# A change to a kernel

A Trainium2 kernel in raw Bass. Each change is traced through the code before it is run; then its result is given, and at the end why.

## The inputs

From the reference program:

~~~python
D_MODEL = 1024
BATCH = 1
SEQ = 1024
DEPTH = 1
DEC_BATCH = 8
DEC_SEQ = 4
PAST_LEN = 8192
PAGE_SIZE = 128
HEAD_DIM = 128
MIX_WIDTH = D_MODEL // 2
N_HEADS = MIX_WIDTH // HEAD_DIM
N_BRANCH = 3
CONV_W = 4
D_FF = 4 * D_MODEL
CHUNK = 64
EPS = 1e-6
_SPLIT_SIZES = [MIX_WIDTH] * 4 + [N_HEADS] * 2 \
    + [MIX_WIDTH] * 4 + [N_HEADS] * 2 \
    + [MIX_WIDTH] * 4 \
    + [D_MODEL] * N_BRANCH
IN_COLS = sum(_SPLIT_SIZES)
kernel_name = "hybrid_mlstm_gdn_hgrn2_decode_step"
_drawn_inputs = setup_inputs
def setup_inputs(seed: int = 0) -> dict:
    key = jax.random.key(seed)
    ks = iter(jax.random.split(key, 32))
    def nrm(shape, s):
        return jax.random.normal(next(ks), shape, jnp.float32) * s
    W, H, Dh, D = MIX_WIDTH, N_HEADS, HEAD_DIM, D_MODEL
    dt = jnp.exp(jax.random.uniform(next(ks), (DEPTH, H), jnp.float32, math.log(1e-3), math.log(1e-1)))
    inp = {}
    inp['x_prompt'] = nrm((BATCH, SEQ, D), 1.0)
    inp['x_sample'] = nrm((DEC_BATCH, DEC_SEQ, D), 1.0)
    inp['state_mlstm_C'] = nrm((DEPTH, DEC_BATCH, H, Dh, Dh), 0.3)
    inp['state_mlstm_n'] = nrm((DEPTH, DEC_BATCH, H, Dh), 0.3)
    inp['state_mlstm_m'] = nrm((DEPTH, DEC_BATCH, H), 1.0)
    inp['state_gdn_S'] = nrm((DEPTH, DEC_BATCH, H, Dh, Dh), 0.3)
    inp['state_gdn_conv'] = nrm((DEPTH, DEC_BATCH, CONV_W - 1, 3 * W), 1.0)
    inp['state_hgrn_S'] = nrm((DEPTH, DEC_BATCH, H, Dh, Dh), 0.5)
    inp['norm1_w'] = 1.0 + nrm((DEPTH, D), 0.1)
    inp['w_in'] = nrm((DEPTH, D, IN_COLS), D ** -0.5)
    inp['ml_i_bias'] = nrm((DEPTH, H), 0.1)
    inp['ml_f_bias'] = jnp.linspace(3.0, 6.0, H, dtype=jnp.float32) + nrm((DEPTH, H), 0.1)
    inp['ml_norm_w'] = 1.0 + nrm((DEPTH, W), 0.1)
    inp['gd_conv_w'] = nrm((DEPTH, CONV_W, 3 * W), 0.5)
    inp['gd_A_log'] = jnp.log(jax.random.uniform(next(ks), (DEPTH, H), jnp.float32, 1.0, 16.0))
    inp['gd_dt_bias'] = dt + jnp.log(-jnp.expm1(-dt))
    inp['gd_norm_w'] = 1.0 + nrm((DEPTH, Dh), 0.1)
    inp['hg_lb_logits'] = nrm((DEPTH, W), 0.5)
    inp['hg_norm_w'] = 1.0 + nrm((DEPTH, W), 0.1)
    inp['w_branch'] = nrm((DEPTH, N_BRANCH, W, D), W ** -0.5)
    inp['w_out'] = nrm((DEPTH, D, D), D ** -0.5)
    inp['norm2_w'] = 1.0 + nrm((DEPTH, D), 0.1)
    inp['w_up'] = nrm((DEPTH, D, D_FF), D ** -0.5)
    inp['w_down'] = nrm((DEPTH, D_FF, D), 0.5 * D_FF ** -0.5)
    inp['final_norm_w'] = 1.0 + nrm((D,), 0.1)
    return inp
def setup_inputs(seed=0):
    import zlib
    import numpy as np
    out = dict(_drawn_inputs(seed))
    spreads = {}
    factors = {}
    for name, (base, spread) in spreads.items():
        noise = np.random.default_rng([zlib.crc32(name.encode()), seed]).standard_normal(out[name].shape)
        drawn = base * np.exp(spread * noise) if base else spread * noise
        out[name] = __import__('jax').numpy.asarray(drawn.astype(out[name].dtype))
    for name, factor in factors.items():
        out[name] = (out[name] * factor).astype(out[name].dtype)
    return out
~~~

## The kernel

This version passes the check below. Parts that the changes do not touch are left out, as marked.

~~~python
import math
from collections import namedtuple
from contextlib import ExitStack
import numpy as np
import concourse.bass as bass
from concourse import mybir
ALU = mybir.AluOpType
ACT = mybir.ActivationFunctionType
F32 = mybir.dt.float32
F32R = mybir.dt.float32r
P = 128
D_MODEL = 1024
SEQ = 1024
DEC_BATCH = 8
DEC_SEQ = 4
NS = DEC_BATCH * DEC_SEQ
T = SEQ + NS
# ... lines 18 to 22 left out
D_FF = 4 * D_MODEL
EPS = 1e-6
KT = D_MODEL // P
CH = 128
NCH = SEQ // CH
RP = H * NCH
TG = 3
GN = T // TG
NPIECE = 3
# ... lines 32 to 44 left out
OUT0 = MERGE0 + 24
FFN0 = OUT0 + KT
FB = 8
FT = D_FF // P // FB
# ... lines 49 to 54 left out
PC_N1, PC_N2, PC_NF, PC_MLN, PC_GDN, PC_HGN, PC_LB, PC_CONV = 0, 8, 16, 24, 28, 29, 33, 37
PC_ALL = PC_CONV + CONV_W * 12
CC_ID, CC_ONE, CC_NEGP, CC_NEGS, CC_LEV, CC_SEGP, CC_SEGS, CC_IND = 0, 128, 256, 384, 416, 1312, 1824, 1952
# ... lines 58 to 61 left out
def lin(const, step, i):
    return i * step + const
class Steps:
    def __init__(self, sem, names, credit=0):
        self.sem, self.names, self.credit, self.at = sem, names, credit, 0
    def step(self, name):
        assert self.names[self.at % len(self.names)] == name, (name, self.names[self.at % len(self.names)])
        self.at += 1
        return self.sem, 1
    def after(self, name, n=0, ahead=0):
        return self.sem, lin(self.names.index(name) + 1 + self.credit + len(self.names) * ahead, len(self.names), n)
    def all_of(self, n):
        return self.sem, lin(self.credit, len(self.names), n)
class Tile:
    def __init__(self, base, step=0, i=0):
        self.base, self.stride, self.i = base, step, i
    def next(self, k=1):
        return Tile(self.base + k, self.stride, self.i)
    @property
    def slot(self):
        return self.base % 2
    def number(self, times=1, plus=0):
        return lin(self.base * times + plus, self.stride * times, self.i)
    def uses(self, plus=0):
        return lin(self.base // 2 + plus, self.stride // 2, self.i)
    def bank(self, g):
        return (TG * self.base + g) % 2
    def bank_uses(self, g, plus=0):
        return lin((TG * self.base + g) // 2 + plus, TG * self.stride // 2, self.i)
def build(nc, xT, w_proj, w_half, w_full, par, con, rowpar, segrow, m0, conv0, st_ml, st_mn, st_gd, st_hg,
          yT, p_C, p_n, p_m, p_S, p_conv, p_H, s_C, s_n, s_m, s_S, s_conv, s_H):
    proj = nc.dram_tensor("proj", (NPROJ, P, T), F32, kind="Internal").ap()
# ... lines 94 to 96 left out
    yd = nc.dram_tensor("yd", (12, P, T), F32, kind="Internal").ap()
    with ExitStack() as ctx:
        def sb(name, shape, dt=F32):
# ... lines 100 to 106 stand in the diff
        cst = sb("cst", [P, CC_ALL])
        prm = sb("prm", [P, PC_ALL])
        tok = sb("tok", [P, 5, NCH + 1, H])
        tokc = sb("tokc", [P, 5, H])
        lbt = sb("lbt", [P, 7, H])
        ident, ones = cst[:, CC_ID:CC_ID + P], cst[:, CC_ONE:CC_ONE + P]
        arena_of = {}
        def arena(stack, name, shape, dt=F32):
# ... lines 115 to 125 stand in the diff
            r_row = arena(a, "r_row", [RP + H, 7, CH])
            r_tokens = arena(a, "r_tok", [RP + H, 3, CH])
            r_m = arena(a, "r_m", [RP + H, CH])
# ... lines 129 to 141 left out
            r_tok = {TOK_W: r_tokens[:, 0, :], TOK_EWS: r_tokens[:, 1, :], TOK_KD: r_tokens[:, 2, :], TOK_BETA: r_row[:, ROW_BETA, :],
                     TOK_NG: r_in[:, 3, :]}
# ... lines 144 to 149 stand in the diff
            u_o = arena(a, "u_o", [P, 2, T])
# ... lines 151 to 156 stand in the diff
            g_k = arena(a, "g_k", [P, N4])
            g_lf = arena(a, "g_lf", [P, N4])
# ... lines 159 to 175 left out
            g_bks = [g_x[:, 0:N4], g_dq[:, N4:2 * N4]]
            g_rrs = [g_rl, g_m[:, N4 // 2:N4 // 2 + CH]]
# ... lines 178 to 183 stand in the diff
            d_lt = arena(a, "d_lt", [P, N4])
            d_tt = arena(a, "d_tt", [P, N4])
# ... lines 186 to 193 left out
            arena(a, "d_gap1", [P, 10 * T + 64 - 9728 - N4])
# ... lines 195 to 214 left out
            arena(a, "d_gap2", [P, STATES_AT - (10 * T + 64 + 14 * N4 + 8 + 13 * C4s + 24)])
            d_Ss = arena(a, "d_Ss", [P, DEC_BATCH, H, HD])
            sx_lt, sx_tt, sx_at, sx_t, sx_x, sx_zs, sx_mt = [arena(a, f"sx_{n}", [P, C4s]) for n in ("lt", "tt", "at", "t", "x", "zs", "mt")]
            sx_vn, sx_vb, sx_kd = [arena(a, f"sx_{n}", [P, N4]) for n in ("vn", "vb", "kd")]
            GdBufs = namedtuple("GdBufs", "qk v z ze pb bc de db lt tt at t x zs mt vn vb kd r tokc")
# ... lines 220 to 225 stand in the diff
            b_l = arena(a, "b_l", [P, NCH, H, 32])
            b_e = arena(a, "b_e", [P, NCH, H, 32])
            b_u = arena(a, "b_u", [P, 256])
            arena(a, "b_gap1", [P, 17800 - 12672 - 256])
# ... lines 230 to 242 stand in the diff
            mx_h = arena(a, "mx_h", [P, 4 * H * NS])
            mx_bc = arena(a, "mx_bc", [P, 3 * H * NS])
# ... lines 245 to 248 left out
            m_Ns = arena(a, "m_Ns", [P, DEC_BATCH, H])
            m_vx = arena(a, "m_vx", [NS, 2 * DEC_BATCH * HD])
# ... lines 251 to 256 stand in the diff
            e_a = arena(a, "e_a", [P, T])
            e_b = arena(a, "e_b", [P, T])
# ... lines 259 to 264 stand in the diff
        x_ld = [sem(f"x_ld{k}") for k in range(KT)]
        w_loaded = [sem(f"w_loaded{s}") for s in range(2)]
        w_hi_made, w_lo_made, groups_done = sem("w_hi_made"), sem("w_lo_made"), sem("groups_done")
        bank_free = [sem(f"bank_free{b}") for b in range(2)]
        evacuated = sem("evacuated")
        stage_stored = [sem(f"stage_stored{s}") for s in range(2)]
        def steps(name, names, credit=0):
            return Steps(sem(name), names.split(), credit)
        def load_w(sp, t, src, kt=KT):
            if not (isinstance(t.i, int) and t.base < 2):
                sp.wait_ge(w_lo_made, t.number(plus=-1))
            sp.dma_start(w_raw[:, t.slot, 0:kt * P], src).then_inc(w_loaded[t.slot], 16)
        def load_f(sp, t, src, kt=KT):
            buf, loaded, _ = raw(t)
            sp.wait_ge(w_lo_made, t.number(plus=-2))
            sp.dma_start(buf[:, 0:kt * P], src).then_inc(loaded, 16)
# ... lines 281 to 287 stand in the diff
                act.wait_ge(groups_done, t.number(TG, -TG))
            buf, loaded, value = raw(t)
            act.wait_ge(loaded, value)
            nc.scalar.activation(w_hi[t.slot][:, 0:kt, :], buf[:, 0:kt * P].rearrange("p (k m) -> p k m", m=P),
                                 ACT.Copy).then_inc(w_hi_made, 1)
        def make_lo(pool, t, kt=KT):
            pool.wait_ge(w_hi_made, t.number(plus=1))
            nc.gpsimd.tensor_tensor(w_lo[t.slot][:, 0:kt, :], raw(t)[0][:, 0:kt * P].rearrange("p (k m) -> p k m", m=P),
                                    w_hi[t.slot][:, 0:kt, :].bitcast(F32), ALU.subtract).then_inc(w_lo_made, 1)
        def dense(pe, t, g, third, kt=KT, src=None, before=None, pieces=NPIECE):
            hi, lo = src or (xn_hi, xn_lo)
            b = t.bank(g)
            ks = range(kt) if third is None else range(kt * third // pieces, kt * (third + 1) // pieces)
            if ks[0] == 0:
                if g == 0:
                    pe.wait_ge(w_lo_made, t.number(plus=1))
                pe.wait_ge(bank_free[b], t.bank_uses(g, 1))
            cols = slice(g * GN, (g + 1) * GN)
            for k in ks:
                if before is not None:
                    before(g, k)
                last = None
                for n, (w, x) in enumerate(((w_hi, hi), (w_hi, lo), (w_lo, hi))):
                    last = nc.tensor.matmul(D[b][:, 0:GN], w[t.slot][:, k, :], x[:, k, cols],
                                            start=(k == 0 and n == 0), stop=(k == kt - 1 and n == 2))
                if k == kt - 1:
                    last.then_inc(groups_done, 1)
# ... lines 315 to 317 left out
        def evac_proj(act, t, g):
# ... lines 319 to 321 left out
            if g == 0 and not (isinstance(t.i, int) and t.base < 2):
                act.wait_ge(stage_stored[t.slot], lin(16 * stage_uses(t.base, t.slot), 8 * t.stride, t.i))
            act.wait_ge(groups_done, t.number(TG, g + 1))
            nc.scalar.activation(stage[:, t.slot, g * GN:(g + 1) * GN], D[t.bank(g)][:, 0:GN],
                                 ACT.Copy).then_inc(bank_free[t.bank(g)], 1)
            if g == TG - 1:
                act.wait_ge(bank_free[t.bank(2)], t.bank_uses(2, 2))
                act.wait_ge(bank_free[t.bank(1)], t.bank_uses(1, 2))
                at = GZ_TILE + 1 + t.base - LAST_Z if isinstance(t.i, int) and LAST_Z <= t.base < GD0 else t.number()
                act.dma_start(proj[at], stage[:, t.slot, :]).then_inc(stage_stored[t.slot], 16)
# ... lines 332 to 355 left out
        def evac_conv(act, t, g):
            c = t.base - CONV0
            buf = conv_in(c)
# ... lines 359 to 362 left out
            bank = D[t.bank(g)]
# ... lines 364 to 379 left out
        def conv_post(kind, eng, op, c):
# ... lines 381 to 383 left out
            def cols(g):
                return slice(g * GN, (g + 1) * GN)
# ... lines 386 to 569 left out
        class Filler:
# ... lines 571 to 581 left out
            def __call__(self):
                np_ = self.pieces
                total = self.n * TG * np_
# ... lines 585 to 644 left out
        def after_chunks(eng, n, of, out=None):
# ... lines 646 to 677 left out
        def hgrn_prep(kind, eng, n, ahead, part, sample):
# ... lines 679 to 780 left out
            if kind == "pool":
# ... lines 782 to 791 left out
                if part == 1:
# ... lines 793 to 803 left out
                    if sample:
                        g4 = "p (g c) -> p g c"
                        last = g_b[:, 0:C4].rearrange(g4, c=DEC_SEQ)[:, :, DEC_SEQ - 1:DEC_SEQ]
# ... lines 807 to 821 left out
        def hgrn(kind, eng, n, slot, sample, with_next=False):
# ... lines 823 to 1056 left out
        def rows(kind, eng, slot):
            last = CH - 1
# ... lines 1059 to 1070 left out
            if kind == "dve":
# ... lines 1072 to 1124 left out
                def ends(x):
# ... lines 1126 to 1254 left out
        def gdn(kind, eng, n, slot, sample, with_next=False, between=None):
# ... lines 1256 to 1633 left out
        def mlstm(kind, eng, n, slot, sample):
# ... lines 1635 to 1672 left out
            UB, ELW, EM = (hn(r_bc, k * C4) for k in range(3))
            if kind == "dve":
# ... lines 1675 to 1702 left out
                eng.tensor_tensor(tk(m_kt), tk(M[4]), tokc[0:N, TOK_EWS, :].unsqueeze(2).to_broadcast([N, H, HD]), ALU.mult).then_inc(*dve_.step("kt"))
# ... lines 1704 to 1717 left out
                if sample:
                    ends = r_bc[:, C4:2 * C4].rearrange("p (h b c) -> p b h c", b=DEC_BATCH, c=DEC_SEQ)[:, :, :, DEC_SEQ - 1]
# ... lines 1720 to 1727 left out
                else:
                    last = ELW[:, :, N - 1:N]
# ... lines 1730 to 1800 left out
            if kind == "pe":
# ... lines 1802 to 1848 left out
                else:
# ... lines 1850 to 1852 left out
                    for h in range(H):
                        i = eng.matmul(M[0][:, h:h + 1], tk(m_kt, h), ones[:, 0:1], start=True, stop=True)
# ... lines 1855 to 1857 left out
                i = eng.matmul(M[4][:, 0:C4], ones, m_sq[:, 0:C4], start=True, stop=True)
# ... lines 1859 to 1867 left out
                    slot()
        sums = " ".join(f"q{k}" for k in range(KT))
# ... lines 1870 to 1882 stand in the diff
                if kind == "act":
                    eng.wait_ge(*dve_.after(f"a{k - 2}"))
                    for g in range(TG):
                        cols = slice(g * GN, (g + 1) * GN)
                        ready(eng, k, (g,))
                        eng.activation(sqs[k % 2][:, cols], x[:, k, cols], ACT.Square).then_inc(*act_.step(f"q{k}{g}"))
                return
            if kind == "act":
                ready(eng, k)
                if k >= 2:
                    eng.wait_ge(*dve_.after(f"a{k - 2}"))
                eng.activation(sqs[k % 2], x[:, k, :], ACT.Square).then_inc(*act_.step(f"q{k}"))
            if kind == "dve":
                eng.wait_ge(*act_.after(f"q{k}"))
                if k == 0:
                    eng.tensor_copy(total, sqs[0]).then_inc(*dve_.step("a0"))
                else:
                    eng.wait_ge(*dve_.after(f"a{k - 1}"))
                    eng.tensor_tensor(total, total, sqs[k % 2], ALU.add).then_inc(*dve_.step(f"a{k}"))
        SQUARES = [(nsq[:, :], ntmp[:, :]), (stage[:, 0, :], stage[:, 1, :])]
        def first_sum(kind, eng, k):
            pair, (a, b) = k // 2, SQUARES[k // 2 % 2]
            if kind == "act":
                eng.wait_ge(x_ld[k], 16)
                if k >= 4:
                    eng.wait_ge(*nm_pe["1"].after(f"p{pair - 2}"))
                eng.activation((a, b)[k % 2], xin[:, k, :], ACT.Square).then_inc(*nm_act["1"].step(f"q{k}"))
            if kind == "dve" and k % 2:
                eng.wait_ge(*nm_act["1"].after(f"q{k}"))
                eng.tensor_tensor(a, a, b, ALU.add).then_inc(*nm_dve["1"].step(f"a{pair}"))
            if kind == "pe" and k % 2:
                eng.wait_ge(*nm_dve["1"].after(f"a{pair}"))
                for g in range(TG):
                    i = eng.matmul(M[g][:, 0:GN], ones, a[:, g * GN:(g + 1) * GN], start=k == 1, stop=k == KT - 1)
                    if k == KT - 1:
                        i.then_inc(*nm_pe["1"].step(f"s{g}"))
                if k < KT - 1:
                    i.then_inc(*nm_pe["1"].step(f"p{pair}"))
        LAG = 6
        PAIR = {(t, g): 2 * g + t for t in range(2) for g in range(TG)}
        def first_pair(kind, eng):
            banks = [[M[3], M[4], M[5]], [D[1], D[0], M[0]]]
            def evac(t, g):
                eng.wait_ge(groups_done, PAIR[t, g] + 1)
                b = Tile(t).bank(g)
                eng.activation(stage[:, t, g * GN:(g + 1) * GN], banks[t][g][:, 0:GN], ACT.Copy).then_inc(bank_free[b], 1)
            def store(t):
                eng.wait_ge(bank_free[0], 1 + 3)
# ... lines 1931 to 1933 left out
            if kind == "pe":
                for i in range(TG * KT + LAG):
                    for t, j in ((0, i), (1, i - LAG)):
# ... lines 1937 to 1948 left out
                        for n, (w, x) in enumerate(((w_hi, xn_hi), (w_hi, xn_lo), (w_lo, xn_hi))):
                            last = nc.tensor.matmul(banks[t][g][:, 0:GN], w[t][:, k, :], x[:, k, g * GN:(g + 1) * GN],
# ... lines 1951 to 1964 left out
        def norm_scale(kind, eng, which, x, total, rs, tmp, col, groups=range(TG)):
            act_, dve_, pe_ = nm_act[which], nm_dve[which], nm_pe[which]
            def cols(g):
                return slice(g * GN, (g + 1) * GN)
            def piece(i):
                return tmp[i % 2][:, cols(i // 2 % TG)]
            def root(g):
                eng.wait_ge(*pe_.after(f"s{g}"))
                eng.activation(rs[:, cols(g)], M[g][:, 0:GN], ACT.Ln, bias=EPS, scale=1.0 / D_MODEL).then_inc(*act_.step(f"l{g}"))
                eng.wait_ge(*act_.after(f"l{g}"))
                eng.activation(rs[:, cols(g)], rs[:, cols(g)], ACT.Exp, scale=-0.5).then_inc(*act_.step(f"r{g}"))
            if kind == "act":
                for g in range(1 if which == "1" else TG):
                    root(g)
                for i, (g, k) in enumerate(PIECES if which != "3" else ()):
# ... lines 1980 to 1982 left out
                    eng.activation(xn_hi[:, k, cols(g)], piece(i), ACT.Copy).then_inc(*act_.step(f"h{i}"))
            if kind == "dve" and which == "3":
                for g, k in PIECES:
                    if k == 0:
                        eng.wait_ge(*act_.after(f"r{g}"))
                    eng.scalar_tensor_tensor(x[:, k, cols(g)], x[:, k, cols(g)], prm[:, col + k:col + k + 1], rs[:, cols(g)], ALU.mult, ALU.mult).then_inc(*dve_.step(f"s{g}{k}"))
            elif kind == "dve":
                def low(i):
                    g, k = PIECES[i]
                    eng.wait_ge(*act_.after(f"h{i}"))
                    eng.tensor_tensor(xn_lo[:, k, cols(g)], piece(i), xn_hi[:, k, cols(g)].bitcast(F32), ALU.subtract).then_inc(*dve_.step(f"l{i}"))
                for i, (g, k) in enumerate(PIECES):
# ... lines 1995 to 1998 left out
                    eng.scalar_tensor_tensor(piece(i), x[:, k, cols(g)], prm[:, col + k:col + k + 1], rs[:, cols(g)], ALU.mult, ALU.mult).then_inc(*dve_.step(f"s{i}"))
# ... lines 2000 to 2002 left out
            if kind == "pe" and which == "3":
                eng.wait_ge(*dve_.after(f"a{KT - 2}"))
                for g in groups:
# ... lines 2006 to 2017 stand in the diff
        resid_ld = [sem(f"resid_ld{s}") for s in range(3)]
        f_loaded = [sem(f"f_loaded{s}") for s in range(3)]
        y_high, y_low = sem("y_high"), sem("y_low")
        gate_ld = [sem(f"gate_ld{s}") for s in range(2)]
        gate_sig, merged = sem("gate_sig"), sem("merged")
        mg_hi, mg_lo = sem("mg_hi"), sem("mg_lo")
        f_relu, f_sq, f_hi, f_lo, f_acc = sem("f_relu"), sem("f_sq"), sem("f_hi"), sem("f_lo"), sem("f_acc")
# ... lines 2025 to 2027 left out
        ybuf = [e_a[:, :], e_b[:, :]] + [e_3[:, k, :] for k in range(3)]
        def split_y(kind, eng, j):
            b, k, buf = ORDER[j // 4], j % 4, j % 5
            if kind == "sp":
# ... lines 2032 to 2037 left out
                if j >= 5:
                    eng.wait_ge(y_low, j - 4)
                eng.dma_start(ybuf[buf], yd[4 * b + k]).then_inc(y_ld[buf], 16)
            if kind == ("dve" if j < 4 else "act"):
                if j == 4 or j == 8:
                    eng.wait_ge(groups_done, TG * (NPROJ if j == 4 else MERGE0 + KT))
                eng.wait_ge(y_ld[buf], 16 * (j // 5 + 1))
                if j < 4:
                    eng.tensor_copy(Y_AT[b][0][:, k, :], ybuf[buf]).then_inc(y_high, 1)
                else:
                    eng.activation(Y_AT[b][0][:, k, :], ybuf[buf], ACT.Copy).then_inc(y_high, 1)
            if kind == "dve":
                eng.wait_ge(y_high, j + 1)
                eng.tensor_tensor(Y_AT[b][1][:, k, :], ybuf[buf], Y_AT[b][0][:, k, :].bitcast(F32), ALU.subtract).then_inc(y_low, 1)
        def split_merged(kind, eng, d):
            if kind == "act":
                eng.wait_ge(groups_done, TG * (MERGE0 + 16))
                eng.wait_ge(merged, TG * (16 + d + 1))
                eng.activation(xn_hi[:, d, :], acc[:, d, :], ACT.Copy).then_inc(mg_hi, 1)
            if kind == "dve":
                eng.wait_ge(mg_hi, d + 1)
                eng.tensor_tensor(xn_lo[:, d, :], acc[:, d, :], xn_hi[:, d, :].bitcast(F32), ALU.subtract).then_inc(mg_lo, 1)
# ... lines 2060 to 2086 left out
        def merge_pair(kind, eng, j0, i=0, next_kt=4):
            nb = j0 // KT
            b = ORDER[nb]
            for s in range(2):
# ... lines 2091 to 2093 left out
                if kind == "gates":
                    if j0:
                        eng.wait_ge(merged, lin(TG * (j0 + s - 1), 2 * TG, i))
                    eng.dma_start(stage[:, s, :], proj[lin(GATE_TILE + KT * b + j0 % KT + s, 2, i)], ).then_inc(gate_ld[s], 16)
                if kind == "act":
                    make_hi(eng, t.next(), next_kt if s == 1 else 4)
                    eng.wait_ge(gate_ld[s], lin(16 * (j0 // 2 + 1), 16, i))
                    eng.activation(stage[:, s, :], stage[:, s, :], ACT.Sigmoid).then_inc(gate_sig, 1)
                if kind == "pool":
                    make_lo(eng, t.next(), next_kt if s == 1 else 4)
                if kind == "pe":
                    for g in range(TG):
                        dense(eng, t, g, None, 4, Y_AT[b])
                if kind == "dve":
                    eng.wait_ge(gate_sig, lin(j0 + s + 1, 2, i))
                    for g in range(TG):
                        cols = slice(g * GN, (g + 1) * GN)
                        eng.wait_ge(groups_done, t.number(TG, g + 1))
                        if nb == 0:
                            if j0 + s + g == 0:
                                eng.wait_ge(states_out, 16 * 3)
                            eng.tensor_tensor(acc[:, j0 % KT + s, cols], D[t.bank(g)][:, 0:GN], stage[:, s, cols], ALU.mult).then_inc(bank_free[t.bank(g)], 1)
                            eng.wait_ge(bank_free[t.bank(g)], t.bank_uses(g, 2))
                            eng.sem_inc(merged, 1)
                            continue
                        eng.tensor_tensor(e_c[:, cols], D[t.bank(g)][:, 0:GN], stage[:, s, cols], ALU.mult).then_inc(bank_free[t.bank(g)], 1)
                        eng.wait_ge(bank_free[t.bank(g)], t.bank_uses(g, 2))
                        if j0 + s + g:
                            eng.wait_ge(merged, lin(TG * (j0 + s) + g, 2 * TG, i))
                        a = acc[:, bass.ds(d, 1), cols].squeeze(1)
                        eng.tensor_tensor(a, a, e_c[:, cols], ALU.add).then_inc(merged, 1)
        def read_out(eng, t, groups=range(TG)):
            for g in groups:
                eng.wait_ge(bank_free[t.bank(g)], t.bank_uses(g, 2))
# ... lines 2128 to 2141 stand in the diff
            if kind == "pe":
                for g in range(TG):
                    dense(eng, t, g, None, before=(lambda g, k: eng.wait_ge(mg_lo, k + 1)) if d == 0 else None)
            if kind == "dve":
                eng.wait_ge(resid_ld[d % 3], 16 * (d // 3 + 1))
# ... lines 2147 to 2158 stand in the diff
                more = not (last and m == FT + KT - 1)
                blk_groups = TG * FT
                if kind == "sp":
                    if m < FT:
                        load_f(eng, t, w_full[lin(KT + m, FT, i)])
                    else:
                        load_f(eng, t, w_half[lin(24 + m - FT, KT, i)], FT)
                if kind == "pool" and more:
                    make_lo(eng, t.next(), nkt)
                if kind == "act" and more:
                    make_hi(eng, t.next(), nkt)
# ... lines 2170 to 2212 stand in the diff
            return x.rearrange("b h k v -> k (b h) v")
        def flat_bh(x):
# ... lines 2215 to 2227 left out
        def mix_program(kind, eng):
# ... lines 2229 to 2235 left out
            for name, mixer, first, slots, slots_s, tiles_s in mixers:
# ... lines 2237 to 2302 left out
        def _(sp):
# ... lines 2304 to 2395 left out
            out(of_state(s_C), flat_bh(m_Cs), states_out)
            stored_all(sp, NPROJ)
# ... lines 2398 to 2405 stand in the diff
                if k % 2:
                    cols = slice(g * GN, (g + 1) * GN)
                    sp.wait_ge(*nm_dve["3"].after(f"s{g}{k}"))
                    sp.dma_start(yT[k - 1:k + 1, :, cols].rearrange("k p t -> p k t"), acc[:, k - 1:k + 1, cols]).then_inc(y_st, 16)
            sp.wait_ge(y_st, 16 * TG * KT // 2)
        @block.gpsimd
        def _(pool):
# ... lines 2413 to 2426 left out
            with pool.Fori(0, FB - 1) as i:
                ffn_block("pool", pool, i, False)
            ffn_block("pool", pool, FB - 1, True)
        @block.scalar
        def _(act):
            for b in range(2):
                act.sem_inc(bank_free[b], 1)
            act.preload_act_table_set("natural_log_exp_and_others")
            act.wait_ge(*lb_dve.after("d"))
            act.activation(lbt[:, 1, :], lbt[:, 0, :], ACT.Exp).then_inc(*lb_act.step("e"))
            act.wait_ge(*lb_dve.after("om"))
            act.activation(lbt[:, 6, :], lbt[:, 5, :], ACT.Ln).then_inc(*lb_act.step("ln"))
            for k in range(KT):
                if k == KT - 2:
                    make_hi(act, Tile(0))
                first_sum("act", act, k)
            make_hi(act, Tile(1))
            norm_scale("act", act, "1", xin, stage[:, 0, :], nrs[:, :], (nsq[:, :], ntmp[:, :]), PC_N1)
            mix_program("act", act)
            merge_all("act", act)
# ... lines 2447 to 2457 stand in the diff
            logits = prm[:, PC_LB:PC_LB + H]
            dve.tensor_tensor(lbt[:, 0, :], logits, logits, ALU.subtract).then_inc(*lb_dve.step("d"))
# ... lines 2460 to 2464 left out
            dve.tensor_tensor(lbt[:, 4, :], lbt[:, 3, :], lbt[:, 3, :], ALU.subtract).then_inc(*lb_dve.step("lb"))
# ... lines 2466 to 2471 left out
            norm_scale("dve", dve, "1", xin, stage[:, 0, :], nrs[:, :], (nsq[:, :], ntmp[:, :]), PC_N1)
            mix_program("dve", dve)
# ... lines 2474 to 2485 stand in the diff
            for k in range(KT):
                first_sum("pe", pe, k)
            mix_program("pe", pe)
# ... lines 2489 to 2499 stand in the diff
    c = np.zeros((P, CC_ALL), np.float32)
    c[:, CC_ID:CC_ID + P] = s == t
# ... lines 2502 to 2586 left out
~~~

## The check

Each version is built for the chip and then run in the instruction-level simulator with its race detector on. The run must end, and the outputs must be finite and agree with the reference within bounds. A version can fail by a data race, a semaphore race, a deadlock, NaN or inf, wrong values, a read of memory that it has not written, or a refusal by the build. The simulator fills memory that was never written with NaN and refuses most reads of bytes that still belong to an earlier tile.

## Change 1, to the kernel above

~~~diff
--- before.py
+++ after.py
@@ -100,7 +100,6 @@
             return ctx.enter_context(nc.sbuf_tensor(name, shape, dt))
         def sem(name):
             return ctx.enter_context(nc.semaphore(name))
-        xn_hi, xn_lo = sb("xn_hi", [P, KT, T], F32R), sb("xn_lo", [P, KT, T], F32R)
         w_raw = sb("w_raw", [P, 2, KT * P])
         w_hi, w_lo = [sb(f"w_hi{s}", [P, KT, P], F32R) for s in range(2)], [sb(f"w_lo{s}", [P, KT, P], F32R) for s in range(2)]
         stage = sb("stage", [P, 2, T])
@@ -115,11 +114,13 @@
             arena_of[name] = stack.enter_context(nc.sbuf_tensor(name, shape, dt))
             return arena_of[name]
         with ExitStack() as a:
+            xn_hi, xn_lo = arena(a, "xn_hi", [P, KT, T], F32R), arena(a, "xn_lo", [P, KT, T], F32R)
             xin = arena(a, "xin", [P, KT, T])
             nsq = arena(a, "nsq", [P, T])
             ntmp = arena(a, "ntmp", [P, T])
             nrs = arena(a, "nrs", [P, T])
         with ExitStack() as a:
+            arena(a, "xn_gap1", [P, 2 * KT * T])
             arena(a, "r_gap", [P, 13184])
             r_in = arena(a, "r_in", [RP + H, 4, CH])
             r_a = arena(a, "r_a", [RP + H, 3, CH])
@@ -144,6 +145,7 @@
         N4 = H * CH
         STATES_AT = 19712
         with ExitStack() as a:
+            arena(a, "xn_gap2", [P, 2 * KT * T])
             u_x = arena(a, "u_x", [P, 2, CONV_LEN])
             arena(a, "u_gap", [P, 4 * T - 2 * CONV_LEN])
             u_e = arena(a, "u_e", [P, 2, CONV_LEN])
@@ -151,6 +153,7 @@
             u_q = arena(a, "u_q", [P, T])
             u_r = arena(a, "u_r", [P, T])
         with ExitStack() as a:
+            arena(a, "xn_gap3", [P, 2 * KT * T])
             g_x = arena(a, "g_x", [P, 3 * N4])
             g_sg = arena(a, "g_sg", [P, 3 * N4])
             g_sl = arena(a, "g_sl", [P, 2 * N4])
@@ -178,6 +181,7 @@
             g_long = [[g_lg[:, m * N4:(m + 1) * N4] for m in range(6)],
                       [g_x[:, 0:N4], g_sg[:, N4 // 4:N4], g_k, g_lf, g_b, g_x[:, N4:2 * N4]]]
         with ExitStack() as a:
+            arena(a, "xn_gap4", [P, 2 * KT * T])
             d_mt = arena(a, "d_mt", [P, 2 * N4])
             d_at = arena(a, "d_at", [P, N4])
             arena(a, "d_gap0", [P, 4 * N4])
@@ -220,6 +224,7 @@
             gd_bufs = [GdBufs(d_qk, d_v, d_z, d_ze, d_pb, d_bc, d_de, d_db, d_lt, d_tt, d_at, d_t, d_x, d_zs, d_mt, d_lt, d_vb, d_kd, d_r, tokc),
                        GdBufs(sx_qk, sx_v, sx_z, sx_ze, sx_pb, sx_bc, sx_de, sx_db, sx_lt, sx_tt, sx_at, sx_t, sx_x, sx_zs, sx_mt, sx_vn, sx_vb, sx_kd, sx_r, sx_tokc)]
         with ExitStack() as a:
+            arena(a, "xn_gap5", [P, 2 * KT * T])
             arena(a, "b_gap", [P, 2 * CONV_LEN])
             b_t = arena(a, "b_t", [P, 32, 32])
             arena(a, "b_gap0", [P, 10624 - 2 * CONV_LEN - 1024])
@@ -230,13 +235,16 @@
             b_tt = arena(a, "b_tt", [P, 32, 32])
             b_a = arena(a, "b_a", [P, 32, 32])
         with ExitStack() as a:
+            arena(a, "xn_gap6", [P, 2 * KT * T])
             arena(a, "t_gap", [P, 27648 - 2 * N4 - 32])
             d_t0 = arena(a, "d_t0", [P, N4])
             d_tt0 = arena(a, "d_tt0", [P, N4])
         with ExitStack() as a:
+            arena(a, "xn_gap7", [P, 2 * KT * T])
             arena(a, "dx_gap", [P, 15104])
             d_vx = arena(a, "d_vx", [P, 2 * DEC_BATCH * HD])
         with ExitStack() as a:
+            arena(a, "xn_gap8", [P, 2 * KT * T])
             m_ks, m_e, m_pt, m_so, m_gw, m_qw, m_vt, m_kt, m_dn, m_rd, m_h, m_sq, m_y, m_C, m_qn = [
                 arena(a, f"m_{n}", [P, N4]) for n in ("ks", "e", "pt", "so", "gw", "qw", "vt", "kt", "dn", "rd", "h", "sq", "y", "C", "qn")]
             m_in = arena(a, "m_in", [P, 4 * N4])
@@ -251,6 +259,7 @@
             arena(a, "m_gap2", [P, STATES_AT - 17200])
             m_Cs = arena(a, "m_Cs", [P, DEC_BATCH, H, HD])
         with ExitStack() as a:
+            arena(a, "xn_gap9", [P, 2 * KT * T])
             acc = arena(a, "acc", [P, KT, T])
             y_hi = arena(a, "y_hi", [P, 4, T], F32R)
             y_lo = arena(a, "y_lo", [P, 4, T], F32R)
@@ -259,6 +268,20 @@
             e_c = arena(a, "e_c", [P, T])
             arena(a, "e_gap", [P, STATES_AT + DEC_BATCH * H * HD - 19 * T])
             e_3 = arena(a, "e_3", [P, 3, T])
+        with ExitStack() as a:
+            h_hi = arena(a, "h_hi", [P, FT, T], F32R)
+            h_lo = arena(a, "h_lo", [P, FT, T], F32R)
+            FU = [arena(a, f"f_u{n}", [P, T]) for n in range(2)]
+            FV = [arena(a, f"f_v{n}", [P, T]) for n in range(2)]
+            SQ3 = [arena(a, f"f_q{n}", [P, T])[:, :] for n in range(2)]
+            SUM3 = arena(a, "f_sum", [P, T])[:, :]
+            RS2 = arena(a, "f_rs", [P, T])[:, :]
+            arena(a, "z_gap", [P, KT, T])
+            z_hi = arena(a, "z_hi", [P, KT, T], F32R)
+            z_lo = arena(a, "z_lo", [P, KT, T], F32R)
+            z_sum = arena(a, "z_sum", [P, T])
+            f_w = arena(a, "f_w", [P, KT * P])
+        RS3 = stage[:, 0, :]
         D = [ctx.enter_context(nc.psum_tensor(f"D{i}", [P, 512], F32)) for i in range(2)]
         M = [ctx.enter_context(nc.psum_tensor(f"M{i}", [P, 512], F32)) for i in range(6)]
         const_ld, masks_ld = sem("const_ld"), sem("masks_ld")
@@ -281,7 +304,8 @@
         def raw(t):
             if t.base >= FFN0:
                 s, use = (t.base - FFN0) % 3, (t.base - FFN0) // 3
-                return e_3[:, s, 0:KT * P], f_loaded[s], lin(16 * (use + 1), 16 * t.stride // 3, t.i)
+                buf = f_w[:, :] if s == 0 else w_raw[:, (FFN0 + s) % 2, :]
+                return buf, f_loaded[s], lin(16 * (use + 1), 16 * t.stride // 3, t.i)
             return w_raw[:, t.slot, :], w_loaded[t.slot], lin(16 * (t.base // 2 + 1), 8 * t.stride, t.i)
         def make_hi(act, t, kt=KT):
             if not (isinstance(t.i, int) and t.base < 2):
@@ -1870,13 +1894,13 @@
         ends = " ".join(f"q{k}" for k in range(KT - 1)) + " " + " ".join(f"q{KT - 1}{g}" for g in range(TG))
         roots = " ".join(f"l{g} r{g}" for g in range(TG))
         PIECES = [(g, k) for g in range(TG) for k in range(KT)]
-        nm_act = {w: steps(f"nm{w}_act", f"{ends if w == '3' else sums} {roots}" + ("" if w == "3" else " " + " ".join(f"h{i}" for i in range(TG * KT)))) for w in "23"}
+        nm_act = {w: steps(f"nm{w}_act", f"{ends if w == '3' else sums} {roots}" + ("" if w == "3" else " " + " ".join(f"h{i}" for i in range(TG * KT)))) for w in "3"}
         hi_of = [f"h{i}" for i in range(TG * KT)]
         nm_act["1"] = steps("nm_first", f"{sums} l0 r0 " + " ".join(hi_of[0:4]) + " l1 r1 " + " ".join(hi_of[4:6]) + " l2 r2 " + " ".join(hi_of[6:]))
         lows = "s0 " + " ".join(f"s{i + 1} l{i}" for i in range(TG * KT - 1)) + f" l{TG * KT - 1}"
         nm_dve = {w: steps(f"nm{w}_dve", " ".join(f"a{k}" for k in range(KT // 2 if w == "1" else KT - (w == "3"))) + " "
-                           + (" ".join(f"s{g}{k}" for g, k in PIECES) if w == "3" else lows)) for w in "123"}
-        nm_pe = {w: steps(f"nm{w}_pe", ("" if w != "1" else " ".join(f"p{k}" for k in range(KT // 2 - 1)) + " ") + " ".join(f"s{g}" for g in range(TG))) for w in "123"}
+                           + (" ".join(f"s{g}{k}" for g, k in PIECES) if w == "3" else lows)) for w in "13"}
+        nm_pe = {w: steps(f"nm{w}_pe", ("" if w != "1" else " ".join(f"p{k}" for k in range(KT // 2 - 1)) + " ") + " ".join(f"s{g}" for g in range(TG))) for w in "13"}
         def norm_sum(kind, eng, which, x, sqs, total, k, ready=None):
             act_, dve_ = nm_act[which], nm_dve[which]
             if which == "3" and k == KT - 1:
@@ -2006,12 +2030,53 @@
                     eng.matmul(M[g][:, 0:GN], ones, total[:, cols(g)], start=True, stop=False)
                     eng.wait_ge(*act_.after(f"q{KT - 1}{g}"))
                     eng.matmul(M[g][:, 0:GN], ones, tmp[1][:, cols(g)], start=False, stop=True).then_inc(*pe_.step(f"s{g}"))
-            elif kind == "pe":
-                eng.wait_ge(*dve_.after(f"a{KT - 1}"))
-                for g in range(TG):
-                    eng.matmul(M[g][:, 0:GN], ones, total[:, cols(g)], start=True, stop=True).then_inc(*pe_.step(f"s{g}"))
-        def normed(which, g):
-            return nm_dve[which].after(f"l{(g + 1) * KT - 1}")
+        n2_act = steps("n2_act", " ".join(f"q{k} h{k}" for k in range(KT - 1)) + " " + " ".join(f"h7{g} q7{g}" for g in range(TG)) + f" {roots}")
+        n2_dve = steps("n2_dve", " ".join(f"a{k} z{k}" for k in range(KT - 1)) + " " + " ".join(f"z7{g} a7{g}" for g in range(TG)))
+        n2_pe = steps("n2_pe", " ".join(f"s{g}" for g in range(TG)))
+        def up_input(kind, eng, k):
+            w2, sq = prm[:, PC_N2 + k:PC_N2 + k + 1], stage[:, k % 2, :]
+            if kind == "act":
+                read_out(eng, Tile(OUT0 + k), (1, 2))
+                if k >= 2:
+                    eng.wait_ge(*n2_dve.after(f"a{k - 2}"))
+                eng.activation(sq, acc[:, k, :], ACT.Square).then_inc(*n2_act.step(f"q{k}"))
+                eng.activation(z_hi[:, k, :], acc[:, k, :], ACT.Copy, scale=w2).then_inc(*n2_act.step(f"h{k}"))
+            if kind == "dve":
+                eng.wait_ge(*n2_act.after(f"q{k}"))
+                if k == 0:
+                    eng.tensor_copy(z_sum[:, :], sq).then_inc(*n2_dve.step("a0"))
+                else:
+                    eng.wait_ge(*n2_dve.after(f"a{k - 1}"))
+                    eng.tensor_tensor(z_sum[:, :], z_sum[:, :], sq, ALU.add).then_inc(*n2_dve.step(f"a{k}"))
+                eng.wait_ge(*n2_act.after(f"h{k}"))
+                eng.scalar_tensor_tensor(z_lo[:, k, :], acc[:, k, :], w2, z_hi[:, k, :].bitcast(F32), ALU.mult, ALU.subtract).then_inc(*n2_dve.step(f"z{k}"))
+        def up_input_end(kind, eng, g):
+            k, cols = KT - 1, slice(g * GN, (g + 1) * GN)
+            w2, sq = prm[:, PC_N2 + k:PC_N2 + k + 1], stage[:, k % 2, cols]
+            if kind == "act":
+                read_out(eng, Tile(OUT0 + k), (g,))
+                eng.activation(z_hi[:, k, cols], acc[:, k, cols], ACT.Copy, scale=w2).then_inc(*n2_act.step(f"h7{g}"))
+                if g == 0:
+                    eng.wait_ge(*n2_dve.after(f"a{k - 2}"))
+                eng.activation(sq, acc[:, k, cols], ACT.Square).then_inc(*n2_act.step(f"q7{g}"))
+            if kind == "dve":
+                eng.wait_ge(*n2_act.after(f"h7{g}"))
+                eng.scalar_tensor_tensor(z_lo[:, k, cols], acc[:, k, cols], w2, z_hi[:, k, cols].bitcast(F32), ALU.mult, ALU.subtract).then_inc(*n2_dve.step(f"z7{g}"))
+                eng.wait_ge(*n2_act.after(f"q7{g}"))
+                if g == 0:
+                    eng.wait_ge(*n2_dve.after(f"a{k - 1}"))
+                eng.tensor_tensor(z_sum[:, cols], z_sum[:, cols], sq, ALU.add).then_inc(*n2_dve.step(f"a7{g}"))
+        def up_scale(kind, eng):
+            for g in range(TG):
+                cols = slice(g * GN, (g + 1) * GN)
+                if kind == "pe":
+                    eng.wait_ge(*n2_dve.after(f"a7{g}"))
+                    eng.matmul(M[g][:, 0:GN], ones, z_sum[:, cols], start=True, stop=True).then_inc(*n2_pe.step(f"s{g}"))
+                if kind == "act":
+                    eng.wait_ge(*n2_pe.after(f"s{g}"))
+                    eng.activation(RS2[:, cols], M[g][:, 0:GN], ACT.Ln, bias=EPS, scale=1.0 / D_MODEL).then_inc(*n2_act.step(f"l{g}"))
+                    eng.wait_ge(*n2_act.after(f"l{g}"))
+                    eng.activation(RS2[:, cols], RS2[:, cols], ACT.Exp, scale=-0.5).then_inc(*n2_act.step(f"r{g}"))
         ORDER = [HG, GD, ML]
         Y_AT = {HG: (y_hi[:, :, :], y_lo[:, :, :]), GD: (xn_hi[:, 0:4, :], xn_lo[:, 0:4, :]), ML: (y_hi[:, :, :], y_lo[:, :, :])}
         y_ld = [sem(f"y_ld{s}") for s in range(5)]
@@ -2128,14 +2193,11 @@
         def out_proj(kind, eng, d):
             t = Tile(OUT0 + d)
             if kind == "sp":
-                if d >= 3:
-                    read_out(eng, Tile(OUT0 + d - 3), (1, 2))
-                else:
-                    eng.wait_ge(y_low, 12)
-                eng.dma_start(e_3[:, d % 3, :], xT[d]).then_inc(resid_ld[d % 3], 16)
+                eng.wait_ge(mg_lo, d + 1)
+                eng.dma_start(acc[:, d, :], xT[d]).then_inc(resid_ld[d % 3], 16)
                 if d + 2 < KT:
                     load_w(eng, Tile(OUT0 + d + 2), w_full[d + 2])
-            if kind == "act" and d < KT - 1:
+            if kind == "act":
                 make_hi(eng, t.next())
             if kind == "pool":
                 make_lo(eng, t.next())
@@ -2147,12 +2209,17 @@
                 for g in range(TG):
                     cols = slice(g * GN, (g + 1) * GN)
                     eng.wait_ge(groups_done, t.number(TG, g + 1))
-                    eng.tensor_tensor(acc[:, d, cols], D[t.bank(g)][:, 0:GN], e_3[:, d % 3, cols], ALU.add).then_inc(bank_free[t.bank(g)], 1)
-            for k in ([d - 1] if 0 < d else []) + ([d] if d == KT - 1 else []):
-                norm_sum(kind, eng, "2", acc, (e_a[:, :], e_b[:, :]), e_c[:, :], k, lambda e, k: read_out(e, Tile(OUT0 + k), (1, 2)))
+                    eng.tensor_tensor(acc[:, d, cols], D[t.bank(g)][:, 0:GN], acc[:, d, cols], ALU.add).then_inc(bank_free[t.bank(g)], 1)
+                    if d == KT - 1:
+                        if g == 0:
+                            up_input(kind, eng, d - 1)
+                        up_input_end(kind, eng, g)
+            if 0 < d and not (kind == "dve" and d == KT - 1):
+                up_input(kind, eng, d - 1)
             if kind == "act" and d == KT - 1:
-                make_hi(eng, t.next())
-        def ffn_block(kind, eng, i, last):
+                for g in range(TG):
+                    up_input_end(kind, eng, g)
+        def ffn_block(kind, eng, i, last, first=False):
             for m in range(FT + KT):
                 t = Tile(FFN0 + m, FT + KT, i) if not isinstance(i, int) else Tile(FFN0 + m + (FT + KT) * i)
                 kt, nkt = (KT, KT if m < FT - 1 else FT) if m < FT else (FT, FT if m < FT + KT - 1 else KT)
@@ -2170,43 +2237,44 @@
                 if kind == "pe":
                     for g in range(TG):
                         if m == 0:
-                            eng.wait_ge(*normed("2", g))
+                            eng.wait_ge(*n2_dve.after(f"z7{g}"))
                         if m == FT:
                             eng.wait_ge(f_lo, lin(blk_groups - TG + g + 3, blk_groups, i))
                         if g == TG - 1 and not more:
-                            norm_scale("pe", eng, "3", acc, e_c[:, :], None, (e_a[:, :], e_b[:, :]), PC_NF, (0,))
-                        dense(eng, t, g, None, kt, None if m < FT else (y_hi, y_lo))
-                if m == 0 and kind == "act":
-                    eng.wait_ge(*normed("2", TG - 1))
+                            norm_scale("pe", eng, "3", acc, SUM3, None, SQ3, PC_NF, (0,))
+                        dense(eng, t, g, None, kt, (z_hi, z_lo) if m < FT else (h_hi, h_lo))
+                        if first and m == g == 0:
+                            up_scale("pe", eng)
                 if m < FT and kind in ("act", "dve"):
                     for g in range(TG):
                         cols = slice(g * GN, (g + 1) * GN)
                         c = TG * m + g
-                        u, v = (e_a, e_b) if c % 2 == 0 else (e_c, stage[:, 0, :])
-                        u, v = u[:, cols], v[:, cols]
+                        u, v = FU[c % 2][:, cols], FV[c % 2][:, cols]
                         if kind == "act":
                             eng.wait_ge(f_lo, lin(c + 1, blk_groups, i))
-                            eng.wait_ge(groups_done, t.number(TG, g + 1))
-                            eng.activation(u, D[t.bank(g)][:, 0:GN], ACT.Relu).then_inc(bank_free[t.bank(g)], 1)
                             eng.wait_ge(bank_free[t.bank(g)], t.bank_uses(g, 2))
                             eng.activation(v, u, ACT.Square).then_inc(f_sq, 1)
                             eng.wait_ge(f_sq, lin(c + 1, blk_groups, i))
-                            eng.activation(y_hi[:, m, cols], v, ACT.Copy).then_inc(f_hi, 1)
+                            eng.activation(h_hi[:, m, cols], v, ACT.Copy).then_inc(f_hi, 1)
                         else:
+                            if m == 0:
+                                eng.wait_ge(*n2_act.after(f"r{g}"))
+                            eng.wait_ge(groups_done, t.number(TG, g + 1))
+                            eng.scalar_tensor_tensor(u, D[t.bank(g)][:, 0:GN], 0.0, RS2[:, cols], ALU.max, ALU.mult).then_inc(bank_free[t.bank(g)], 1)
                             eng.wait_ge(f_hi, lin(c + 1, blk_groups, i))
-                            eng.tensor_tensor(y_lo[:, m, cols], v, y_hi[:, m, cols].bitcast(F32), ALU.subtract).then_inc(f_lo, 1)
+                            eng.tensor_tensor(h_lo[:, m, cols], v, h_hi[:, m, cols].bitcast(F32), ALU.subtract).then_inc(f_lo, 1)
                 if m >= FT and kind == "dve":
                     for g in range(TG):
                         cols = slice(g * GN, (g + 1) * GN)
                         eng.wait_ge(groups_done, t.number(TG, g + 1))
                         eng.tensor_tensor(acc[:, m - FT, cols], acc[:, m - FT, cols], D[t.bank(g)][:, 0:GN], ALU.add).then_inc(bank_free[t.bank(g)], 1)
                         if g == 0 and not more:
-                            norm_sum(kind, eng, "3", acc, (e_a[:, :], e_b[:, :]), e_c[:, :], KT - 2)
+                            norm_sum(kind, eng, "3", acc, SQ3, SUM3, KT - 2)
                 if last and m >= FT and (kind == "act" or kind == "dve" and more):
                     if m == FT and kind == "act":
                         eng.wait_ge(f_lo, 2 + TG * FT * FB)
                     for k in ([m - FT - 1] if m > FT else []) + ([KT - 1] if m == FT + KT - 1 else []):
-                        norm_sum(kind, eng, "3", acc, (e_a[:, :], e_b[:, :]), e_c[:, :], k,
+                        norm_sum(kind, eng, "3", acc, SQ3, SUM3, k,
                                  lambda e, k, of=(1, 2): read_out(e, Tile(FFN0 + FT + k + (FT + KT) * i), of))
         ready, n_out = sem("ready"), sem("n_out")
         def of_state(x):
@@ -2398,8 +2466,6 @@
             merge_all("sp", sp)
             for d in range(KT):
                 out_proj("sp", sp, d)
-            for d in range(KT - 3, KT):
-                read_out(sp, Tile(OUT0 + d), (1, 2))
             with sp.Fori(0, FB) as i:
                 ffn_block("sp", sp, i, False)
             for g, k in PIECES:
@@ -2447,11 +2513,11 @@
             act.preload_act_table_set("natural_log_exp_and_others")
             for d in range(KT):
                 out_proj("act", act, d)
-            norm_scale("act", act, "2", acc, e_c[:, :], stage[:, 0, :], (e_a[:, :], e_b[:, :]), PC_N2)
+            up_scale("act", act)
             with act.Fori(0, FB - 1) as i:
                 ffn_block("act", act, i, False)
             ffn_block("act", act, FB - 1, True)
-            norm_scale("act", act, "3", acc, e_c[:, :], stage[:, 0, :], None, PC_NF)
+            norm_scale("act", act, "3", acc, SUM3, RS3, None, PC_NF)
         @block.vector
         def _(dve):
             dve.wait_ge(const_ld, 32)
@@ -2474,12 +2540,11 @@
             merge_all("dve", dve)
             for d in range(KT):
                 out_proj("dve", dve, d)
-            norm_scale("dve", dve, "2", acc, e_c[:, :], stage[:, 0, :], (e_a[:, :], e_b[:, :]), PC_N2)
             dve.sem_inc(f_lo, 2)
             with dve.Fori(0, FB - 1) as i:
                 ffn_block("dve", dve, i, False)
             ffn_block("dve", dve, FB - 1, True)
-            norm_scale("dve", dve, "3", acc, e_c[:, :], stage[:, 0, :], None, PC_NF)
+            norm_scale("dve", dve, "3", acc, SUM3, RS3, None, PC_NF)
         @block.tensor
         def _(pe):
             pe.wait_ge(const_ld, 32)
@@ -2489,11 +2554,11 @@
             merge_all("pe", pe)
             for d in range(KT):
                 out_proj("pe", pe, d)
-            norm_scale("pe", pe, "2", acc, e_c[:, :], None, None, PC_N2)
-            with pe.Fori(0, FB - 1) as i:
+            ffn_block("pe", pe, 0, False, True)
+            with pe.Fori(1, FB - 1) as i:
                 ffn_block("pe", pe, i, False)
             ffn_block("pe", pe, FB - 1, True)
-            norm_scale("pe", pe, "3", acc, e_c[:, :], None, (e_a[:, :], e_b[:, :]), PC_NF, (1, 2))
+            norm_scale("pe", pe, "3", acc, SUM3, None, SQ3, PC_NF, (1, 2))
 def constants():
     s, t = np.arange(P)[:, None], np.arange(P)[None, :]
     seq = np.arange(NS) // DEC_SEQ
~~~

### Trace

1. Hunks, in order.
- `xn_hi`, `xn_lo` move from fixed SBUF into the first arena. Gaps of `2 * KT * T` move every other arena up by the same amount.
- A new arena holds `h_hi`, `h_lo`, `FU`, `FV`, `SQ3`, `SUM3`, `RS2`, `z_gap`, `z_hi`, `z_lo`, `z_sum`, `f_w`. `RS3` is `stage[:, 0, :]`.
- `raw(t)`: FFN weight slots become `f_w` and the two halves of `w_raw`, instead of `e_3`.
- Norm 2 lists go; `n2_act`, `n2_dve`, `n2_pe`, `up_input`, `up_input_end`, `up_scale` come in, using PSUM `M[0..2]`.
- `out_proj`: the residual is loaded into `acc[:, d, :]` after `mg_lo`; the SP `read_out` waits go.
- `ffn_block`: inputs are `z_hi`/`z_lo`; DVE evacuates with relu and `RS2`; PE runs block 0 outside its loop.
- SP loses the loop of `read_out` for `OUT0+5..7`.

2. Arena addresses, in floats with T = 1056. Is `acc` left alone? The gap is 16T, so `acc` is 16T..24T. In the new arena `h_hi` and `h_lo` take 8T, and `FU`, `FV`, `SQ3`, `SUM3`, `RS2` take 8T. `z_gap` is therefore 16T..24T, exactly `acc`. `z_hi` is 24T..32T (over `y_hi`, `y_lo`), `z_lo` 32T..40T, `z_sum` 40T..41T, and `f_w` 43296..44320.

3. Space. The `t_gap` arena ends at 16896 + 27648 - 1024 - 32 + 1024 = 44512. The new arena ends at 44320, and `xn` has left the fixed area, so the printed arenas show no growth.

4. Is `z_hi` written while `y_hi`/`y_lo` are still read? ACT writes `z_hi` k=0 after `read_out(eng, Tile(OUT0 + k), (1, 2))`. That wait needs DVE evacuations of an OUT tile, hence PE work issued after every merge matmul. The Trainium skill has matmuls completing in program order, so the old reads are over.

5. Is `z_lo` written over states still being stored? `m_Cs` is 36608..40704, inside `z_lo`. DVE is the writer and has passed `eng.wait_ge(states_out, 16 * 3)` in the merge. The same wait already guards `acc` and `e_c`. Whether 48 is the full total stands partly in left-out lines.

6. New operands. DVE `scalar_tensor_tensor(u, D[..], 0.0, RS2, max, mult)` has one PSUM tensor input and one SBUF input, which is legal. ACT Copy with scale `w2`, a `[P, 1]` operand, is legal. `RS2` is written by ACT after `n2_pe` `s{g}`. That matmul follows every OUT matmul that read `xn_lo`, and DVE waits for `r{g}`.

7. Step lists. For ACT, d = 1..7 gives `q0 h0` .. `q6 h6`, then `h7g q7g`, then the roots, which matches. For DVE at d = 7, g = 0, `up_input` of k = 6 comes first and then `z70 a70`, which matches. Can PE hang on `a7{g}`? It waits after the first FFN group, whose only wait on `n2_dve` is for `z70`. The OUT group evacuations feeding `a71` and `a72` do not depend on FFN matmuls. No cycle appears.

8. Residual loads. Does `resid_ld[d % 3]` still have one load in flight? SP issues d after `mg_lo` d+1 and after `load_w` of earlier trips. `load_w(OUT0 + d + 2)` waits for `w_lo_made` ≥ OUT0+d+1, so tile OUT0+d is split. Its `make_hi` waited for the groups of OUT0+d-2. Group 2 of a tile reuses group 0's bank, so DVE has passed that tile's residual wait. For d = 3, tile OUT0's wait is passed before reuse; for d = 6, tile OUT0+3's is.
For d = 7 there is no `load_w` at d = 6. The newest proof is the one at d = 5, giving OUT0+3, whereas the semaphore's previous load is d = 4. The increments of d = 7 are thus unordered with DVE's `resid_ld[1]` ≥ 32 for d = 4. The skill warns that two DMAs in flight on one semaphore can fill each other's count. In normal timing d = 4 has long landed, but this is a possible semaphore race.

9. FFN weight slots. Steady state: tile t uses slot (t - FFN0) % 3, whose previous tile is t-3. `load_f` waits `sp.wait_ge(w_lo_made, t.number(plus=-2))`. Since `w_lo_made` is j+1 after tile j, a count of t-2 means tile t-3 is split. A stride of 12 keeps the slots aligned, so this holds from FFN0+3 on.

10. Two of the first three trips share memory with the OUT tiles.
- FFN0 goes to `f_w`, last used as part of `e_3`. SP has passed `mg_lo` ≥ 8, after all `ybuf` reads.
- FFN0+2 goes to `w_raw[(FFN0 + 2) % 2]`, last used by tile FFN0-2. Its wait is count FFN0, so FFN0-1 and all before it are split. Closed.
- FFN0+1 goes to `w_raw[(FFN0 + 1) % 2]`. The last OUT tile, OUT0+7 = FFN0-1, uses `w_raw[t.slot]` with slot (FFN0-1) % 2, the same half. The wait is `w_lo_made` ≥ FFN0-1, which means only FFN0-2 has been split. Reusing this half requires count FFN0.

11. Does another SP wait cover it? Before this load SP does only `mg_lo` ≥ 8, the `acc[7]` load, and the FFN0 load with count FFN0-2. The removed `read_out(sp, Tile(OUT0 + d), (1, 2))` for d = 7 would have required OUT0+7's matmuls done, and so its split done. With it gone, nothing orders the DMA against ACT `make_hi` and Pool `make_lo` of OUT0+7.

12. How wide is the window? Count FFN0-1 comes once OUT0+6 is split, which needs only the groups of OUT0+4 done. `make_hi` of OUT0+7 waits for `groups_done` of TG*(OUT0+6), that is, for all groups of OUT0+5. Those are 72 matmuls of 352 columns, more than 10 µs cold or roughly that warm. A 512 KiB load takes a few microseconds. The weights w_full of FFN tile 1 therefore overwrite the half before or while ACT and Pool read OUT0+7's weights. No semaphore orders the write with those reads.

13. Remaining places. `stage` as the squares buffer: DVE's merge reads end before `mg_hi`/`mg_lo`, and k-2 reuse waits for `a{k-2}`. `FU`, `FV` and `h_hi`: ACT waits for `f_lo` ≥ c+1 and `bank_free`, and DVE writes `u` for c+2 only after `f_hi` for c+1, by which time ACT has read the earlier `u`. `SQ3` and `SUM3` lie over dead `xn_lo`.

14. Weighing. The unguarded load of FFN0+1 into `w_raw` is present on every schedule and its window is wide. The residual semaphore at d = 7 comes earlier in program order, but it needs a late d = 4 load to matter. The forecast is a data race on `w_raw` between the SP load and the split of the last output-projection tile. A semaphore race on `resid_ld[1]` is the second candidate.

Verdict before the run: it fails with a data race (chance of passing: 4 in 100).

### Result

The version failed with a semaphore race.

~~~text
SemaphoreRace: SP (I-986) increments semaphore 214:resid_ld1 from 32 to 48 and is not ordered after DVE (I-5224)'s wait for it >= 32, which can be met by SP (I-976) (incremented it to 32) and also by this update: on hardware the wait may pass after either.
~~~

## Trying a fix

Step 8 found it: `SP (I-986)` is the `acc` load of d = 7, raising `resid_ld1` to 48, `SP (I-976)` that of d = 4, and `DVE (I-5224)` waits for 32. SP lacks d = 4's evacuation before d = 7; the removed `read_out` supplied it. Steps 10 to 12 hold too: FFN0+1 takes the wrong `w_raw` half.

~~~diff
--- before.py
+++ after.py
@@ -305,5 +305,5 @@
             if t.base >= FFN0:
                 s, use = (t.base - FFN0) % 3, (t.base - FFN0) // 3
-                buf = f_w[:, :] if s == 0 else w_raw[:, (FFN0 + s) % 2, :]
+                buf = f_w[:, :] if s == 0 else w_raw[:, (FFN0 + s + 1) % 2, :]
                 return buf, f_loaded[s], lin(16 * (use + 1), 16 * t.stride // 3, t.i)
             return w_raw[:, t.slot, :], w_loaded[t.slot], lin(16 * (t.base // 2 + 1), 8 * t.stride, t.i)
@@ -2195,4 +2195,6 @@
             if kind == "sp":
                 eng.wait_ge(mg_lo, d + 1)
+                if d >= 3:
+                    read_out(eng, Tile(OUT0 + d - 3), (1, 2))
                 eng.dma_start(acc[:, d, :], xT[d]).then_inc(resid_ld[d % 3], 16)
                 if d + 2 < KT:
~~~

DVE evacuates tile d-3 after its residual wait, so `read_out` orders every reuse of the semaphore. No cycle appears: that evacuation needs no load of trip d. With the halves swapped, FFN0+1 follows tile FFN0-2 at count FFN0-1, and FFN0+2 follows FFN0-1 at count FFN0, exactly what `load_f` waits for. Space is unchanged. The remaining risk is a hidden race where `z_lo` lies over the states, guarded by a total in left-out lines. Chance of passing: 85 in 100.

The patched version passed the check.

The run confirms that the patched version passes in the simulator; it was not run on a chip. It cures the fault: `read_out` orders each reuse of a residual semaphore. At d = 3 to 6 the first group was already proved consumed, so there it only adds waits for later groups and gives up some of SP's run-ahead. No run tested the `w_raw` hunk alone, so that fault and its cure rest on the counts.

## Why change 1 failed

The rule, from the settled points: an increment that a wait did not count is safe when it is ordered after that wait, or after the increments that the wait counted. Before the change the `read_out` of tile OUT0+d-3 gave the first order at every reuse; change 1 left neither order at d = 7.

For the `w_raw` half, a load must follow the split of the last tile that used it; before the change the FFN tiles were loaded into `e_3`, outside `w_raw`.

The Trainium skill's DMA page says a wait can pass early when two DMAs in flight share a semaphore. A chip would be harmed only if load 4 were still landing when load 7 starts; nothing printed settles that (not run).

The trace in hindsight. Step 8 found the exact pair with the right arithmetic. It called it "a possible semaphore race" but played it down: "In normal timing d = 4 has long landed". Step 14 repeated this with "it needs a late d = 4 load to matter". That assumed the checker weighs landing times, while the missing order alone is enough. Step 14 itself noted that this fault comes earlier in program order: SP issues the `acc[7]` load before any `load_f`. That should have placed it first. Step 10 is also inexact where it says that `f_w` was last used as part of `e_3`: `e_3` ends at 43872, and the rest of `f_w`, up to 44320, lies over `d_t0`, `d_tt0`, `g_lg` and `g_rl`, whose uses stand in left-out lines.

The second fault, steps 10 to 12, has sound counts, but the first run stopped before reporting it, and no run showed it. The patched version removes it without a new wait: each of the two first loads into `w_raw` now meets a half that its existing count proves split.

To carry over. When a change removes waits on a queue whose DMAs share semaphores in rotation, prove for every trip, the last ones included, that the next increment is ordered after the consumer's previous wait or after the increments which that wait counted; an argument from likely landing times does not supply that order.
